# Inter-chunk output term of the SSD scan computed in token-major layout with split F32R matmuls; decay factors kept on chip; SBUF tiles rearranged to make room

A Trainium2 kernel in Tile, reviewed for correctness before it was run.

## The reference

~~~python
import math
import jax, jax.numpy as jnp
from jax import lax
import numpy as np
D_MODEL = 1024
BATCH = 1
SEQ = 128
DEPTH = 1
DEC_BATCH = 1
DEC_SEQ = 1024
PAST_LEN = 128
GRID_W = 64
F_WIDTH = D_MODEL
F_GROUPS = 4
F_GROUP_W = F_WIDTH // F_GROUPS
D_INNER = 2 * D_MODEL
SSD_HEAD_DIM = 64
SSD_HEADS = D_INNER // SSD_HEAD_DIM
SSD_GROUPS = 8
D_STATE = 128
CONV_K = 3
CONV_DIM = D_INNER + 2 * SSD_GROUPS * D_STATE
CHUNK = 128
EPS = 1e-6
IN_WIDTH = 2 * F_WIDTH + D_INNER + CONV_DIM + 2 * SSD_HEADS + 2 * D_MODEL
kernel_name = "hybrid_fnet_ssd_prefix_diffusion_step"
def rmsnorm(x, w):
    xf = x.astype(jnp.float32)
    y = xf * lax.rsqrt(jnp.mean(xf * xf, axis=-1, keepdims=True) + EPS)
    return y.astype(x.dtype) * w
def grouped_rmsnorm(x, w, groups):
    shp = x.shape
    xf = x.astype(jnp.float32).reshape(shp[:-1] + (groups, shp[-1] // groups))
    y = xf * lax.rsqrt(jnp.mean(xf * xf, axis=-1, keepdims=True) + EPS)
    return y.reshape(shp).astype(x.dtype) * w
def centred_dwconv(u, w, b):
    out = lax.conv_general_dilated(
        u, w[:, None, :].astype(u.dtype), window_strides=(1,),
        padding=[(CONV_K // 2, CONV_K // 2)],
        dimension_numbers=("NWC", "WIO", "NWC"),
        feature_group_count=u.shape[-1])
    return out + b
def fourier_mix(u, on_grid):
    bt, L, _ = u.shape
    uf = u.astype(jnp.float32)
    if on_grid:
        rows = L // GRID_W
        uf = uf.reshape(bt, rows, GRID_W, F_GROUPS, F_GROUP_W)
        axes = (1, 2, 4)
    else:
        uf = uf.reshape(bt, L, F_GROUPS, F_GROUP_W)
        axes = (1, 3)
    out = jnp.fft.fftn(uf, axes=axes, norm="ortho").real
    return out.reshape(bt, L, F_WIDTH).astype(u.dtype)
def ssd_scan(x, dt, a, b_mat, c_mat, init_state):
    bt, L, H, P = x.shape
    G, N = b_mat.shape[-2], b_mat.shape[-1]
    R = H // G
    nc = L // CHUNK
    xf = x.astype(jnp.float32)
    dtf = dt.astype(jnp.float32)
    xdt = (xf * dtf[..., None]).reshape(bt, nc, CHUNK, G, R, P)
    bc = b_mat.astype(jnp.float32).reshape(bt, nc, CHUNK, G, N)
    cc = c_mat.astype(jnp.float32).reshape(bt, nc, CHUNK, G, N)
    da = (dtf * a.astype(jnp.float32)).reshape(bt, nc, CHUNK, G, R).transpose(0, 3, 4, 1, 2)
    acs = jnp.cumsum(da, axis=-1)
    seg = acs[..., :, None] - acs[..., None, :]
    tri = jnp.tril(jnp.ones((CHUNK, CHUNK), dtype=bool))
    lmat = jnp.exp(jnp.where(tri, seg, -jnp.inf))
    y_diag = jnp.einsum("bclgn,bcsgn,bgrcls,bcsgrp->bclgrp", cc, bc, lmat, xdt)
    decay_states = jnp.exp(acs[..., -1:] - acs)
    chunk_states = jnp.einsum("bcsgn,bgrcs,bcsgrp->bcgrpn", bc, decay_states, xdt)
    chunk_decay = jnp.exp(acs[..., -1])
    def step(s, inp):
        cs, cd = inp
        return s * cd[..., None, None] + cs, s
    s0 = init_state.astype(jnp.float32).reshape(bt, G, R, P, N)
    final, states_in = lax.scan(step, s0, (jnp.moveaxis(chunk_states, 1, 0), jnp.moveaxis(chunk_decay, 3, 0)))
    states_in = jnp.moveaxis(states_in, 0, 1)
    y_off = jnp.einsum("bclgn,bcgrpn,bgrcl->bclgrp", cc, states_in, jnp.exp(acs))
    y = (y_diag + y_off).reshape(bt, L, H, P).astype(x.dtype)
    return y, final.reshape(bt, H, P, N)
def bidir_ssd(xs, dt_f, dt_b, a_f, a_b, b_mat, c_mat, init_f, init_b):
    flip = lambda t: jnp.flip(t, axis=1)
    y_f, s_f = ssd_scan(xs, dt_f, a_f, b_mat, c_mat, init_f)
    y_b, s_b = ssd_scan(flip(xs), flip(dt_b), a_b, flip(b_mat), flip(c_mat), init_b)
    return y_f + flip(y_b), s_f, s_b
def trunk_layer(x, cond, init_f, init_b, on_grid, ada_w, ada_b, pre_w, post_w, w_in, conv_w, conv_b,
                dtb_f, dtb_b, alog_f, alog_b, d_skip, ssd_norm_w, fnet_w, w_branch_f, w_branch_s, w_out):
    bt, L, _ = x.shape
    ada = jax.nn.silu(cond) @ ada_w + ada_b
    shift, scale, gate = jnp.split(ada[:, None, :], 3, axis=-1)
    h = rmsnorm(x, pre_w) * (1.0 + scale) + shift
    p = h @ w_in
    cuts = np.cumsum([F_WIDTH, F_WIDTH, D_INNER, CONV_DIM, SSD_HEADS, SSD_HEADS, D_MODEL])
    u_f, g_f, z, xbc, dt_f, dt_b, mg_f, mg_s = jnp.split(p, cuts, axis=-1)
    f_out = ((fourier_mix(u_f, on_grid) @ fnet_w) * jax.nn.silu(g_f)) @ w_branch_f
    xbc = jax.nn.silu(centred_dwconv(xbc, conv_w, conv_b))
    xs, b_mat, c_mat = jnp.split(xbc, [D_INNER, D_INNER + SSD_GROUPS * D_STATE], axis=-1)
    xs = xs.reshape(bt, L, SSD_HEADS, SSD_HEAD_DIM)
    b_mat = b_mat.reshape(bt, L, SSD_GROUPS, D_STATE)
    c_mat = c_mat.reshape(bt, L, SSD_GROUPS, D_STATE)
    dtf = jax.nn.softplus(dt_f.astype(jnp.float32) + dtb_f)
    dtb = jax.nn.softplus(dt_b.astype(jnp.float32) + dtb_b)
    a_f = -jnp.exp(alog_f.astype(jnp.float32))
    a_b = -jnp.exp(alog_b.astype(jnp.float32))
    y, s_f, s_b = bidir_ssd(xs, dtf, dtb, a_f, a_b, b_mat, c_mat, init_f, init_b)
    y = (y + xs * d_skip[:, None]).reshape(bt, L, D_INNER)
    y = grouped_rmsnorm(y * jax.nn.silu(z), ssd_norm_w, SSD_GROUPS)
    s_out = y @ w_branch_s
    merged = jax.nn.sigmoid(mg_f) * f_out + jax.nn.sigmoid(mg_s) * s_out
    o = merged @ w_out
    return x + gate * rmsnorm(o, post_w), s_f, s_b
def setup_inputs(seed: int = 0) -> dict:
    key = jax.random.key(seed)
    ks = jax.random.split(key, 26)
    nrm = lambda k, shape, s: jax.random.normal(k, shape, jnp.float32) * s
    def dt_bias(k):
        u = jax.random.uniform(k, (DEPTH, SSD_HEADS), jnp.float32)
        dt0 = jnp.exp(u * (math.log(0.1) - math.log(0.001)) + math.log(0.001))
        return dt0 + jnp.log(-jnp.expm1(-dt0))
    st_shape = (DEC_BATCH, DEPTH, SSD_HEADS, SSD_HEAD_DIM, D_STATE)
    return {
        "x_prompt": nrm(ks[0], (BATCH, SEQ, D_MODEL), 1.0),
        "x_sample": nrm(ks[1], (DEC_BATCH, DEC_SEQ, D_MODEL), 1.0),
        "c": nrm(ks[2], (DEC_BATCH, D_MODEL), 1.0),
        "state_ssd_fwd": nrm(ks[3], st_shape, 0.05),
        "state_ssd_bwd": nrm(ks[4], st_shape, 0.05),
        "c_ctx": nrm(ks[5], (D_MODEL,), 1.0),
        "ada_w": nrm(ks[6], (DEPTH, D_MODEL, 3 * D_MODEL), 0.5 * D_MODEL ** -0.5),
        "ada_b": nrm(ks[7], (DEPTH, 3 * D_MODEL), 0.02),
        "pre_norm_w": 1.0 + nrm(ks[8], (DEPTH, D_MODEL), 0.1),
        "post_norm_w": 1.0 + nrm(ks[9], (DEPTH, D_MODEL), 0.1),
        "w_in": nrm(ks[10], (DEPTH, D_MODEL, IN_WIDTH), D_MODEL ** -0.5),
        "conv_w": nrm(ks[11], (DEPTH, CONV_K, CONV_DIM), CONV_K ** -0.5),
        "conv_b": nrm(ks[12], (DEPTH, CONV_DIM), 0.02),
        "dt_bias_fwd": dt_bias(ks[13]),
        "dt_bias_bwd": dt_bias(ks[14]),
        "a_log_fwd": jnp.log(jax.random.uniform(ks[15], (DEPTH, SSD_HEADS), jnp.float32, 1.0, 16.0)),
        "a_log_bwd": jnp.log(jax.random.uniform(ks[16], (DEPTH, SSD_HEADS), jnp.float32, 1.0, 16.0)),
        "d_skip": 1.0 + nrm(ks[17], (DEPTH, SSD_HEADS), 0.1),
        "ssd_norm_w": 1.0 + nrm(ks[18], (DEPTH, D_INNER), 0.1),
        "fnet_w": nrm(ks[19], (DEPTH, F_WIDTH, F_WIDTH), F_WIDTH ** -0.5),
        "w_branch_f": nrm(ks[20], (DEPTH, F_WIDTH, D_MODEL), F_WIDTH ** -0.5),
        "w_branch_s": nrm(ks[21], (DEPTH, D_INNER, D_MODEL), D_INNER ** -0.5),
        "w_out": nrm(ks[22], (DEPTH, D_MODEL, D_MODEL), D_MODEL ** -0.5),
    }
def reference(x_prompt, x_sample, c, state_ssd_fwd, state_ssd_bwd, c_ctx, ada_w, ada_b, pre_norm_w,
              post_norm_w, w_in, conv_w, conv_b, dt_bias_fwd, dt_bias_bwd, a_log_fwd, a_log_bwd, d_skip,
              ssd_norm_w, fnet_w, w_branch_f, w_branch_s, w_out):
    ctx_cond = c_ctx[None, :]
    zero_state = jnp.zeros((x_prompt.shape[0], SSD_HEADS, SSD_HEAD_DIM, D_STATE), jnp.float32)
    xp = x_prompt
    xl = x_sample
    new_f = []
    new_b = []
    for i in range(DEPTH):
        lw = (ada_w[i], ada_b[i], pre_norm_w[i], post_norm_w[i], w_in[i], conv_w[i], conv_b[i],
              dt_bias_fwd[i], dt_bias_bwd[i], a_log_fwd[i], a_log_bwd[i], d_skip[i], ssd_norm_w[i],
              fnet_w[i], w_branch_f[i], w_branch_s[i], w_out[i])
        xp, sf, sb = trunk_layer(xp, ctx_cond, zero_state, zero_state, False, *lw)
        new_f.append(sf)
        new_b.append(sb)
        xl, _, _ = trunk_layer(xl, c, state_ssd_fwd[:, i], state_ssd_bwd[:, i], True, *lw)
    new_state_ssd_fwd = jnp.stack(new_f, axis=1)
    new_state_ssd_bwd = jnp.stack(new_b, axis=1)
    return (xp, xl, new_state_ssd_fwd, new_state_ssd_bwd)
_drawn_inputs = setup_inputs
def setup_inputs(seed=0):
    import zlib
    import numpy as np
    out = dict(_drawn_inputs(seed))
    spreads = {}
    factors = {}
    for name, (base, spread) in spreads.items():
        noise = np.random.default_rng([zlib.crc32(name.encode()), seed]).standard_normal(out[name].shape)
        drawn = base * np.exp(spread * noise) if base else spread * noise
        out[name] = __import__('jax').numpy.asarray(drawn.astype(out[name].dtype))
    for name, factor in factors.items():
        out[name] = (out[name] * factor).astype(out[name].dtype)
    return out
~~~

## The kernel before

This version passed the check below.

Parts that the change does not touch are left out, as marked.

~~~python
import math
from collections import defaultdict
from contextlib import ExitStack
import numpy as np
import concourse.bass as bass
import concourse.tile as tile
from concourse import mybir
from concourse.masks import make_identity
from concourse._compat import with_exitstack
F32 = mybir.dt.float32
F32R = mybir.dt.float32r
AF = mybir.ActivationFunctionType
ALU = mybir.AluOpType
PSUM = bass.MemoryType.PSUM
DRAM = bass.MemoryType.DRAM
P = 128
DM = 1024
LC, LL = 128, 1024
T = LC + LL
KT = DM // P
TH = 384
NG = 8
EPS = 1e-6
NCH = T // P
GATES = (1, 2, 2, 2, 2, 2, 1, 1)
HC, HP = LC // 2 + 2, 33
FO = 2 * HP + 7 * 64
EW = HC + FO
NR = 126
REGULAR = [(r, c) for r in (1, 2, 3) for c in range(32)] + [(r, c) for r in (0, 4) for c in range(1, 16)]
SPECIAL = [(0, 0), (0, 16), (4, 0), (4, 16)]
PAIRS = {(0, 0, 0): (0, 1), (0, 0, 1): (0, 2), (0, 1, 0): (0, 1), (0, 1, 1): (0, 3),
         (1, 0, 1): (1, 3), (1, 1, 0): (2, 3), (1, 1, 1): (1, 2)}
E0, E1 = 258 + HC, 256
PADW = T + 3
U0, GF0, Z0, XS0, B0, C0, DT0, MF0, MS0 = 0, 8, 16, 32, 48, 56, 64, 65, 73
DTT = (2, 12, 40)
AHEAD = {(0, 0): ("a0", "m0", "a1"), (0, 2): ("m1",), (0, 4): ("a2",), (1, 1): ("m2",), (1, 3): ("a3",),
         (1, 5): ("m3",), (2, 2): ("a4",), (2, 5): ("m4",), (3, 2): ("a5",), (3, 5): ("m5",), (4, 2): ("a6",),
         (4, 5): ("m6",), (5, 2): ("a7",), (5, 5): ("m7",)}
AHEAD = {at_: [(f[0], int(f[1])) for f in fs] for at_, fs in AHEAD.items()}
# ... lines 42 to 44 left out
def tile_step(ctx, tc, a, o):
    nc = tc.nc
    ctx.enter_context(tc.manual_schedule(engines={mybir.EngineType.PE}))
    V, S, G, PE = nc.vector, nc.scalar, nc.gpsimd, nc.tensor
    def f32(ap):
# ... lines 50 to 56 left out
    def ts(out, in0, s1, op0, s2=None, op1=None):
        if s2 is None:
            V.tensor_scalar(out, in0, s1, None, op0=op0)
        else:
            V.tensor_scalar(out, in0, s1, s2, op0=op0, op1=op1)
    def split(hi, lo, src, cast=None):
        (cast or S.copy)(hi, src)
        tt(lo, src, f32(hi), ALU.subtract)
    def rsqrt(outs, ins, bias, scale):
        for out, in_ in zip(outs, ins):
            act(out, in_, AF.Ln, bias=bias, scale=scale)
        for out in outs:
            act(out, out, AF.Exp, scale=-0.5)
    def mm3(ps, lhs, rhs, first, last):
        PE.matmul(ps, lhs[0], rhs[0], start=first, stop=False)
        PE.matmul(ps, lhs[0], rhs[1], start=False, stop=False)
        PE.matmul(ps, lhs[1], rhs[0], start=False, stop=last)
    def pool(name, bufs=1, **kw):
        return tc.tile_pool(name=name, bufs=bufs, reuse_waits="tile", **kw)
    cp = ctx.enter_context(pool("cp"))
    wp = ctx.enter_context(pool("wp", 2))
    bigA = ctx.enter_context(pool("bigA", 8))
    dp = ctx.enter_context(tc.tile_pool(name="dp", bufs=1, space=DRAM))
# ... lines 80 to 83 left out
    gq = right.enter_context(pool("gq", 6, side="right"))
    def gt_(name, n=TH + 1):
        return gq.tile([P, TH + 2], F32, tag="gt", name=name)[:, 0:n]
    def gps(name):
        return pg.tile([P, 512], F32, tag="g", name=name)
    d_acs = dp.tile([NCH, 64, P], F32, name="d_acs")
    d_eac = dp.tile([NCH, 64, P], F32, name="d_eac")
    d_dec = dp.tile([64, 8], F32, name="d_dec")
    d_ex = dp.tile([4, 4, DM], F32, name="d_ex")
    d_ev = dp.tile([4, 4, DM], F32, name="d_ev")
    d_gf = dp.tile([8, P, T], F32, name="d_gf")
    d_mf = dp.tile([8, P, T], F32, name="d_mf")
    d_ms = dp.tile([8, P, T], F32, name="d_ms")
    d_y = dp.tile([16, P, T], F32, name="d_y")
    d_acc = dp.tile([8, P, T], F32, name="d_acc")
    d_gp = dp.tile([2, DM], F32, name="d_gp")
    ident = cp.tile([P, P], F32, name="ident")
    make_identity(nc, ident)
    ones = cp.tile([P, P], F32, name="ones")
    V.memset(ones, 1.0)
    onesr = cp.tile([P, P], F32R, name="onesr")
    V.tensor_copy(onesr, ones)
    eps1 = cp.tile([P, 1], F32, name="eps1")
    V.memset(eps1, EPS)
    eps4 = cp.tile([P, 1], F32, name="eps4")
    V.memset(eps4, 4 * EPS)
    conv = cp.tile([P, 32, 4], F32, name="conv")
    dcol = cp.tile([P, 16], F32, name="dcol")
    nwcol = cp.tile([P, 16], F32, name="nwcol")
    mods = cp.tile([P, KT, 2, 2], F32, name="mods")
    rcol = cp.tile([P, 10], F32, name="rcol")
# ... lines 115 to 128 left out
    def load_w(src, name, cast=None):
        wl = wp.tile([P, 8, P], F32R, tag="wl", name=f"wl_{name}")
        wh = wp.tile([P, 8, P], F32R, tag="wh", name=f"wh_{name}")
        wr = wp.tile([P, 8, P], F32, tag="wr", name=f"wr_{name}")
        nc.sync.dma_start(wr, src)
        split(wh, wl, wr, cast)
        return wh, wl
    def kmm(ps, w, rhs, k, sl):
        mm3(ps, (w[0][:, k, :], w[1][:, k, :]), (rhs[k][:, 0, sl], rhs[k][:, 1, sl]), k == 0, k == KT - 1)
    clock = [0]
    events = defaultdict(list)
    def at(step, *ticks):
        for t in ticks:
            events[clock[0] + t].append(step)
    def settle(upto):
        for t in sorted(t for t in events if t <= upto):
            for step in events.pop(t):
                next(step, None)
    def tick():
        clock[0] += 1
        settle(clock[0])
    def gemm(src, rhs, name, pl=None):
        w = load_w(src, name)
        for t in range(3):
            ps = (pl or pm).tile([P, 512], F32, tag="mm", name=f"mm_{name}_{t}")
            for k in range(KT):
                kmm(ps[:, :TH], w, rhs, k, slice(t * TH, (t + 1) * TH))
                if k % 2 and k < KT - 1:
                    tick()
            yield t, ps[:, :TH]
            tick()
    def gemm_k(ws, rhs, pss, ahead=None):
        for k in range(KT):
            for n, (w, ps) in enumerate((w, p) for w, p3 in zip(ws, pss) for p in p3):
                if ahead:
                    ahead(k, n)
                sl = slice(n % 3 * TH, (n % 3 + 1) * TH)
                for i, (u, v) in enumerate(((0, 0), (1, 0), (0, 1))):
                    PE.matmul(ps[:, :TH], w[u][:, k, :], rhs[k][:, v, sl], start=k == 0 and i == 0,
                              stop=k == KT - 1 and i == 2)
        return [[(t, p3[t][:, :TH]) for t in range(3)] for p3 in pss]
    def big(name):
        return bigA.tile([P, 4 * EW], F32R, tag="A", name=name)
    hT = [big(f"hT{k}")[:, 0 : 2 * T].rearrange("p (i t) -> p i t", i=2) for k in range(KT)]
    sc = cp.tile([P, KT, 32], F32, name="sc")
    with pool("sp") as sp:
        xt = []
        for k in range(KT):
            x = sp.tile([P, T], F32, tag="xt", name=f"xt{k}", bufs=8)
            nc.sync.dma_start(x, a["xT"][:, k])
            xt.append(x)
        cT = sp.tile([P, KT, 2], F32, name="cT")
        nc.sync.dma_start(cT, a["condT"])
        adab = sp.tile([P, 2, KT, 2], F32, name="adab")
        nc.sync.dma_start(adab, a["adab"])
        prew = sp.tile([P, KT, 2], F32, name="prew")
        nc.sync.dma_start(prew, a["prew"])
        u = sp.tile([P, KT, 2], F32, name="u")
        ts(u, cT, 0.5, ALU.mult)
        th = sp.tile([P, KT, 2], F32, name="th")
# ... lines 189 to 192 left out
        thirds = [slice(t * TH, (t + 1) * TH) for t in range(3)]
        ps_s = [gps(f"ps_s{t}") for t in range(3)]
        for k in range(0, KT, 2):
            sq = [sp.tile([P, T], F32, tag="sq", name=f"sq{k + i}", bufs=5) for i in range(2)]
            act(sq[0], xt[k], AF.Square)
            for sl in ([slice(0, T)] if k < KT - 2 else thirds):
                act(sq[1][:, sl], xt[k + 1][:, sl], AF.Square)
                tt(sq[0][:, sl], sq[0][:, sl], sq[1][:, sl], ALU.add)
            for t, sl in enumerate(thirds):
                PE.matmul(ps_s[t][:, :TH], ones, sq[0][:, sl], start=k == 0, stop=k == KT - 2)
        first = [load_w(a["w_in"][gates[i][0]], f"g{gates[i][0]}", V.tensor_copy) for i in range(2)]
        rstd = sp.tile([P, T], F32, name="rstd")
        rsqrt([rstd[:, t * TH : (t + 1) * TH] for t in range(3)], [p_[:, :TH] for p_ in ps_s], eps1, 1.0 / DM)
        aw = []
        for j in range(KT):
            w = sp.tile([P, KT, 2, P], F32, tag="aw", name=f"aw{j}", bufs=4)
# ... lines 209 to 215 left out
        def ada(j):
            ps = gps(f"ps_a{j}")
            for k in range(4):
                for q in range(4):
# ... lines 220 to 222 left out
            arows[j] = sp.tile([P, P], F32, tag="arow", name=f"arow{j}", bufs=2)
            (V.tensor_copy if j == 0 else S.copy)(arows[j], ps[:, 0:P])
        def modulated(j):
            ps = gps(f"ps_t{j}")
            PE.transpose(ps[:, 0:P], arows[j], ident)
            col_ = mods[:, j]
            tv = ps[:, 0:P].rearrange("p (h q m) -> p h q m", h=2, q=2)
# ... lines 230 to 237 left out
        def ahead(k, n):
            for f, j in AHEAD.get((k, n), ()):
                (ada if f == "a" else modulated)(j)
        pss = [[pm.tile([P, 512], F32, tag="mm", name=f"mm_g0_{t}") for t in range(3)],
               [gps(f"mm_g1_{t}") for t in range(3)]]
        perm = sp.tile([P, 10, P], F32, tag="aw", name="perm", bufs=4)
        G.memset(perm, 1.0)
        rg = rstd[:, LC:].rearrange("p (r c) -> p r c", c=64)
        for j in range(8):
            a8, b32 = j // 2 % 2 * 8, j % 2 * 32
            for n0, r0, nr, c0, nc_ in ((0, 1, 3, 0, 32), (96, 0, 1, 1, 15), (111, 4, 1, 1, 15)):
                dst = perm[:, j, n0 : n0 + nr * nc_].rearrange("p (r c) -> p r c", c=nc_)
                if j < 4:
                    G.tensor_copy(dst, rg[:, r0 + a8 : r0 + a8 + nr, c0 + b32 : c0 + b32 + nc_])
                    continue
                rows = [-(r + a8) % 16 for r in range(r0, r0 + nr)]
                cols = [-(c + b32) % 64 for c in range(c0, c0 + nc_)]
                rs_ = slice(rows[0], rows[-1] - 1 if rows[-1] else None, -1)
                if cols[0] == 0:
                    G.tensor_copy(dst[:, :, 0:1], rg[:, rs_, 0:1])
                    dst, cols = dst[:, :, 1:], cols[1:]
                G.tensor_copy(dst, rg[:, rs_, cols[0] : cols[-1] - 1 if cols[-1] else None : -1])
        G.tensor_copy(perm[:, 8], rstd[:, 0:LC])
        for n in range(4):
# ... lines 262 to 264 left out
        for it in gemm_k(first, hT, pss, ahead):
            gate_out(gates.pop(0), it)
        ps = gps("ps_r")
        for j in range(10):
            PE.matmul(ps[:, j : j + 1], perm[:, j], ident[:, 0:1], start=True, stop=True)
        V.tensor_copy(rcol, ps[:, 0:10])
    def dt_phase(buf, w, kwN, decB):
        dtc = cp.tile([P, 3], F32, name="dtc")
        nc.sync.dma_start(dtc, a["dtc"])
        tot = cp.tile([P, 5], F32, name="tot")
        dec = cp.tile([64, 8], F32, name="dec")
        act(dtc[:, 2:3], dtc[:, 1:2], AF.Exp)
        xall, eall = buf[:, 0 : 5 * P], buf[:, 5 * P : 10 * P]
        G.memset(xall[64:P, 4 * P :], 0.0)
        wr = wp.tile([P, 8, P], F32, tag="wr", name="wr_dt")[:, :, 0:64]
        nc.sync.dma_start(wr, a["w_in"][DT0][:, :, 0:64])
        split(w[:, :, 0:64], w[:, :, 64:P], wr)
        for t in range(3):
            sl = slice(t * TH, (t + 1) * TH)
            ps = pm.tile([P, 512], F32, tag="mm", name=f"mm_dt_{t}")[:, 0:TH]
            for k in range(KT):
                for i in range(2):
                    PE.matmul(ps, w[:, k], hT[k][:, i, sl], start=k == i == 0, stop=k == KT - 1 and i == 1)
                if k % 4 == 3:
                    tick()
            for half, c0, c1 in (((0, 0, 3),), ((0, 3, 5), (1, 5, 6)), ((1, 6, 9),))[t]:
                p0, p1 = slice(half * 64, half * 64 + 64), slice(64 - half * 64, P - half * 64)
                dst = xall[p0, (c0 - 5 * half) * P : (c1 - 5 * half) * P]
                src = slice((c0 - 3 * t) * P, (c1 - 3 * t) * P)
                act(dst, ps[p1, src], AF.Identity, bias=dtc[p1, 0:1])
                tt(dst, dst, ps[p0, src], ALU.add)
        def part(k0, k1):
            n = k1 - k0
            sl = slice(k0 * P, k1 * P)
            x_ = xall[:, sl]
            y_, r_, s_, p_ = (gt_(f"dt{k0}{i}", n * P) for i in range(4))
            act(y_, x_, AF.Abs)
            act(y_, y_, AF.Exp, scale=-1.0)
            ts(r_, y_, 0.5, ALU.mult, 1.0, ALU.add)
            V.reciprocal(r_, r_)
            stt(s_, y_, 0.5, r_, ALU.mult, ALU.mult)
            act(s_, s_, AF.Square)
            ts(p_, s_, 1.0 / 15, ALU.mult)
            for c in (13, 11, 9, 7, 5, 3):
                stt(p_, p_, 1.0 / c, s_, ALU.add, ALU.mult)
            stt(r_, p_, 1.0, r_, ALU.add, ALU.mult)
            ts(s_, x_, 0.0, ALU.max)
            act(p_, s_, AF.Exp, scale=-1.0)
            tt(y_, y_, r_, ALU.mult)
            tt(y_, y_, s_, ALU.add)
            tt(r_, r_, p_, ALU.mult)
            tt(r_, r_, s_, ALU.add)
            act(r_, r_, AF.Ln)
            stt(x_, x_, 0.0, r_, ALU.min, ALU.add)
            ts(y_, y_, dtc[:, 2:3], ALU.mult, -1.0, ALU.mult)
            V.memset(p_, 1.0)
            sv = s_.rearrange("p (c l) -> p c l", l=P)
            for h0 in (0, 64):
                fw, bw = slice(h0, h0 + 32), slice(h0 + 32, h0 + 64)
                for c0 in range(0, n * P, P):
                    cf, cb = slice(c0, c0 + P), slice(c0 + P - 1, c0 - 1 if c0 else None, -1)
                    V.tensor_tensor_scan(s_[fw, cf], p_[fw, cf], y_[fw, cf], 0.0, op0=ALU.mult, op1=ALU.add)
                    V.tensor_tensor_scan(s_[bw, cb], p_[bw, cb], y_[bw, cb], 0.0, op0=ALU.mult, op1=ALU.add)
                V.tensor_copy(tot[fw, k0:k1].unsqueeze(2), sv[fw, :, P - 1 : P])
                V.tensor_copy(tot[bw, k0:k1].unsqueeze(2), sv[bw, :, 0:1])
            act(y_, s_, AF.Exp)
            for h0, c0, c1 in ((0, k0, k1), (64, 5 + k0, min(5 + k1, NCH))):
                for dst, src in ((d_acs, s_), (d_eac, y_)):
                    nc.sync.dma_start(dst[c0:c1].rearrange("c q l -> q c l"),
                                      src.rearrange("p (c l) -> p c l", l=P)[h0 : h0 + 64, 0 : c1 - c0])
            tt(x_, x_, s_, ALU.subtract)
            tt(p_.rearrange("p (c l) -> p c l", l=P), x_.rearrange("p (c l) -> p c l", l=P),
               tot[:, k0:k1].unsqueeze(2).broadcast_to([P, n, P]), ALU.add)
            act(eall[:, sl], p_, AF.Exp)
            if k1 == 5:
                act(dec[0:32, 0:4], tot[0:32, 1:5], AF.Exp)
                act(dec[0:32, 4:8], tot[64:96, 0:4], AF.Exp)
                act(dec[32:64, 0:4], tot[96:P, 3::-1], AF.Exp)
                act(dec[32:64, 4:8], tot[32:64, 4:0:-1], AF.Exp)
                nc.sync.dma_start(d_dec, dec)
                for h in range(2):
                    for j in range(2):
                        nc.sync.dma_start(decB.rearrange("p (x q) k -> p q x k", q=4)[:, 2 * j + h],
                                          d_dec.rearrange("(x q) k -> q x k", q=4)[2 * h + j].partition_broadcast(P))
            yield
        at(part(0, 2), DTT[0])
        at(part(2, 5), DTT[1])
        at(dt_natural(xall, eall, kwN), DTT[2])
    def dt_natural(xall, eall, kwN):
        for k0, k1 in ((0, 2), (2, 5)):
            for w, src in enumerate((xall, eall)):
                ps = gps(f"dtt{k0}{w}")
                for k in range(k0, k1):
                    PE.transpose(ps[:, (k - k0) * P : (k - k0 + 1) * P], src[:, k * P : (k + 1) * P], ident)
                pv = ps[:, 0 : (k1 - k0) * P].rearrange("p (c h q) -> p h c q", h=2, q=64)
                for h, c0, c1 in ((0, k0, k1), (1, 5 + k0, min(5 + k1, NCH))):
                    V.tensor_copy(kwN[:, c0:c1, w * 64 : w * 64 + 64], pv[:, h, 0 : c1 - c0])
        yield
    def gate_rows(pl, ps):
        ab = pl.tile([P, 2, 512], F32, name="abg")
        nc.sync.dma_start(ab, a["abg"])
        k2 = pl.tile([P, 64], F32, name="k2")
        nc.sync.dma_start(k2, a["k_sum"])
        for k in range(4):
            ws = []
            for i in range(2):
                w = pl.tile([P, DM], F32, tag="wg", name=f"wg{k}{i}", bufs=2)
                nc.sync.dma_start(w, a["ada_g"][k + 4 * i])
                ws.append(w)
            yield
            for q in range(4):
                PE.matmul(ps[0][q * 32 : q * 32 + 32, :], sc[:, k + 4 * (q // 2), :],
                          ws[q // 2][:, (q % 2) * 512 : (q % 2) * 512 + 512],
                          start=k == 0, stop=k == 3, tile_position=(0, q * 32))
        tt(ab[:, 0], ps[0], ab[:, 0], ALU.add)
        yield
        PE.matmul(ps[1][0:64], k2, ab[:, 0], start=True, stop=True)
        tt(ab[0:64, 0], ps[1][0:64], ab[0:64, 1], ALU.mult)
        for q in range(2):
            nc.sync.dma_start(d_gp[:, q * 512 : q * 512 + 512], ab[q * 32 : q * 32 + 2, 0])
        yield
    with pool("sd") as sd, pool("ss") as ss, pool("sx", side="right") as sx:
        kwN = sd.tile([P, NCH, P], F32, name="kwN")
        decB = sd.tile([P, 64, 8], F32, name="decB")
        decv = decB.rearrange("p (d g h) k -> p d g h k", d=2, g=NG)
        kwv = kwN.rearrange("p c (w d g h) -> p c w d g h", w=2, d=2, g=NG)
        knv, wsv = kwv[:, :, 0], kwv[:, :, 1]
        cr = [ss.tile([P, PADW + 1], F32, name=f"cr{i}") for i in range(2)]
        for t_ in cr:
            G.memset(t_, 0.0)
        crn = [0]
        dt_phase(ss.tile([P, NCH, 256], F32, tag="xb", name="dtx").rearrange("p c q -> p (c q)"),
                 ss.tile([P, 8, P], F32R, tag="ct", name="w_dt"), kwN, decB)
        gate(3)
        def evac_pad(dst, t, ps, fn):
            if t == 0:
                fn(dst[:, 1 : 1 + LC], ps[:, 0:LC])
                fn(dst[:, 130 : 130 + TH - LC], ps[:, LC:TH])
            else:
                c0 = 2 + t * TH
                fn(dst[:, c0 : c0 + TH], ps)
        def conv_silu(chunk, cidx, dst, name):
            r = cr[crn[0] % 2]
            crn[0] += 1
            for t, ps in gemm(a["w_in"][chunk], hT, name):
                evac_pad(r, t, ps, S.copy)
            w = conv[:, cidx]
            n = PADW - 1
# ... lines 413 to 417 left out
            stt(dst[:, 1 : 1 + n], r[:, 1 : 1 + n], 1.0, dst[:, 1 : 1 + n], ALU.add, ALU.mult)
        def tr_b(g, c0, bt, bn):
            n = min(4, NCH - c0)
            ps = gps(f"tb{g}_{c0}")
            for i in range(n):
                PE.transpose(ps[:, i * P : (i + 1) * P], bt[:, col(c0 + i) : col(c0 + i) + P], ident)
            pv = ps[:, 0 : n * P].rearrange("p (c q) -> p c q", q=P)
            S.copy(bn[:, 0, c0 : c0 + n], pv)
            tt(bn[:, 1, c0 : c0 + n], pv, f32(bn[:, 0, c0 : c0 + n]), ALU.subtract)
            yield
        def tr_x(g, c0, xs, xb):
            n = min(2, NCH - c0)
            ps = gps(f"tr{g}_{c0}")
            for i in range(n):
                for j in range(2):
                    PE.transpose(ps[:, (2 * i + j) * P : (2 * i + j + 1) * P],
                                 xs[:, j, col(c0 + i) : col(c0 + i) + P], ident)
            S.copy(xb[:, c0 : c0 + n, :], ps[:, 0 : n * 256].rearrange("p (c q) -> p c q", q=256))
            yield
        def skip(g, xs):
            for j in range(2):
                act(xs[:, j, 1:PADW], xs[:, j, 1:PADW], AF.Identity, scale=dcol[:, 2 * g + j : 2 * g + j + 1])
            yield
        def states(g, k, xb, bn, sts):
            cf, cb = (0, 0) if k < 0 else (1 + k, 8 - k)
            xw = ss.tile([P, 2, 256], F32, tag="xw", name=f"xw{g}_{k}", bufs=1)
            xhl = ss.tile([P, 2, 2, 256], F32R, tag="e", name=f"xhl{g}_{k}", bufs=3)
            xh, xl = xhl[:, 0], xhl[:, 1]
            for d, c in ((0, cf), (1, cb)):
                tt(xw[:, d].rearrange("p (j h q) -> p j h q", j=2, h=2), xb[:, c].rearrange("p (j h q) -> p j h q", j=2, h=2),
                   wsv[:, c, d, g, :].rearrange("p (h j) -> p j h", h=2).unsqueeze(3).broadcast_to([P, 2, 2, 64]), ALU.mult)
            split(xh, xl, xw)
            yield
            ps = gps(f"st{g}_{k}")
            if k < 0:
                mm3(ps, (bn[:, 0, 0], bn[:, 1, 0]), [x.rearrange("p d q -> p (d q)") for x in (xh, xl)], True, True)
                so = ss.tile([P, 1024], F32, tag="ab", name=f"so{g}", bufs=2)[:, 0:512]
                S.copy(so, ps)
                nc.sync.dma_start(o["sout"][g], so)
                return
            st = sts[0]
            for d, c in ((0, cf), (1, cb)):
                mm3(ps[:, d * 256 : d * 256 + 256], (bn[:, 0, c], bn[:, 1, c]), (xh[:, d], xl[:, d]), True, True)
            tt(st[:, k + 1].rearrange("p d (h q) -> p d h q", h=4), st[:, k].rearrange("p d (h q) -> p d h q", h=4),
               decv[:, :, g, :, k].unsqueeze(3).broadcast_to([P, 2, 4, 64]), ALU.mult)
            sv = st[:, k + 1].rearrange("p d q -> p (d q)")
            tt(sv, sv, ps, ALU.add)
        def outputs(g, c, bt, ct, xs, xb, st):
            cc = slice(col(c), col(c) + P)
            ab = ss.tile([P, 2, 4, P], F32, tag="ab", name=f"ab{g}_{c}", bufs=2)
            nc.sync.dma_start(ab.rearrange("p d h l -> p d (h l)"),
                              d_acs[c].rearrange("(d g q) l -> g d (q l)", d=2, g=NG)[g].partition_broadcast(P))
            if c > 0:
                ea = ss.tile([P, 2, 2, P], F32, tag="ea", name=f"ea{g}_{c}", bufs=3)
                for r0 in range(2):
                    nc.sync.dma_start(ea[r0 * 64 : r0 * 64 + 64].rearrange("p d j l -> p d (j l)"),
                                      d_eac[c].rearrange("(d g h j) l -> g h d (j l)", d=2, g=NG, h=2)[g, r0].partition_broadcast(64))
            e = ss.tile([P, 2, 4, P], F32, tag="e", name=f"e{g}_{c}", bufs=3)
            G.affine_select(e[:, 0], ab[:, 0], [[0, 4], [1, P]], ALU.is_ge, -1e30, base=0, channel_multiplier=-1)
            G.affine_select(e[:, 1], ab[:, 1], [[0, 4], [-1, P]], ALU.is_ge, -1e30, base=0, channel_multiplier=1)
            for d in range(2):
                for h in range(4):
                    act(e[:, d, h], e[:, d, h], AF.Exp, bias=knv[:, c, d, g, h : h + 1])
            tt(e[:, 0], e[:, 0], e[:, 1], ALU.add)
            yield
            pcb = gps(f"cb{g}_{c}")
            PE.matmul(pcb[:, 0:P], bt[:, cc], ct[:, cc], start=True, stop=True)
            tt(e[:, 0], e[:, 0], pcb[:, 0:P].unsqueeze(1).broadcast_to([P, 4, P]), ALU.mult)
            yield
            if c > 0:
                po = gps(f"po{g}_{c}")
                for d, k in ((0, c - 1), (1, 8 - c)):
                    for j in range(2):
                        PE.matmul(po[:, (2 * d + j) * P : (2 * d + j + 1) * P], st[:, k, d, j * P : j * P + P],
                                  ct[:, cc], start=True, stop=True)
                tt(ea, po.rearrange("p (d j l) -> p d j l", d=2, j=2), ea, ALU.mult)
                G.tensor_tensor(ea[:, 0], ea[:, 0], ea[:, 1], op=ALU.add)
            py = gps(f"y{g}_{c}")
            for j in range(2):
                for h in (2 * j, 2 * j + 1):
                    r0 = (h % 2) * 64
                    PE.matmul(py[r0 : r0 + 64, j * P : j * P + P], xb[:, c, h * 64 : h * 64 + 64], e[:, 0, h % 2 * 2 + j],
                              start=True, stop=True, tile_position=(0, r0))
            tt(xs[:, :, cc], xs[:, :, cc], py[:, 0 : 2 * P].rearrange("p (j l) -> p j l", j=2), ALU.add)
            if c > 0:
                tt(xs[:, :, cc], xs[:, :, cc], ea[:, 0], ALU.add)
        def gated(t, x, zt):
            for w0, w1, z0 in ((1, 1 + LC, 0), (2 + LC, 2 + TH, LC)) if t == 0 else ((2 + t * TH, 2 + t * TH + TH, 0),):
                tt(x[:, w0:w1], x[:, w0:w1], zt[:, z0 : z0 + w1 - w0], ALU.mult)
            yield
        def norm(g, t, xs, pss):
            sls = [slice(1 + t * 386, min(1 + (t + 1) * 386, PADW)) for t in range(3)]
            sl = sls[t]
            n = sl.stop - sl.start
            q0, q1 = gt_(f"q0{g}{t}", n), gt_(f"q1{g}{t}", n)
            act(q0, xs[:, 0, sl], AF.Square)
            act(q1, xs[:, 1, sl], AF.Square)
            tt(q0, q0, q1, ALU.add)
            qh, ql = (gq.tile([P, TH + 2], F32R, tag="gt", name=f"q{i}{g}{t}")[:, 0:n] for i in "hl")
            split(qh, ql, q0)
            yield
            ps = gps(f"ns{g}{t}")[:, 0:n]
            PE.matmul(ps, onesr, qh, start=True, stop=False)
            PE.matmul(ps, onesr, ql, start=False, stop=True)
            pss.append(ps)
            if t < 2:
                return
            rs = [gt_(f"rs{g}{t}", sl.stop - sl.start) for t, sl in enumerate(sls)]
            rsqrt(rs, pss, eps4, 1.0 / 256)
            for t, sl in enumerate(sls):
                for j in range(2):
                    stt(xs[:, j, sl], xs[:, j, sl], nwcol[:, 2 * g + j : 2 * g + j + 1], rs[t], ALU.mult, ALU.mult)
            for j in range(2):
                nc.sync.dma_start(d_y[2 * g + j][:, 0:LC], xs[:, j, 1 : 1 + LC])
                nc.sync.dma_start(d_y[2 * g + j][:, LC:T], xs[:, j, 130 : 130 + LL])
        for g in range(NG):
            bt = ss.tile([P, PADW + 1], F32, tag="bt", name=f"bt{g}")
            ct = ss.tile([P, PADW + 1], F32, tag="ct", name=f"ct{g}")
            xs = sx.tile([P, 2, PADW + 1], F32, tag="xs", name=f"xs{g}")
            xb = ss.tile([P, NCH, 256], F32, tag="xb", name=f"xb{g}")
            bn = ss.tile([P, 2, NCH, P], F32R, tag="bn", name=f"bn{g}")
            sts = []
            conv_silu(B0 + g, g, bt, f"b{g}")
            for i, c0 in enumerate((0, 4, 8)):
                at(tr_b(g, c0, bt, bn), 16 + i)
            for j in range(2):
                conv_silu(XS0 + 2 * g + j, 16 + 2 * g + j, xs[:, j], f"x{g}{j}")
            for i, c0 in enumerate((0, 2, 4, 6, 8)):
                at(tr_x(g, c0, xs, xb), 11 + i)
            at(skip(g, xs), 16)
            for k in range(-1, 7):
                at(states(g, k, xb, bn, sts), 17 + 3 * k, 21 + 3 * k)
            conv_silu(C0 + g, 8 + g, ct, f"c{g}")
            st = ss.tile([P, 8, 2, 256], F32, tag="st", name=f"st{g}")
            sts.append(st)
            nc.sync.dma_start(st[:, 0], a["s0"][g])
            for i, c in enumerate((0, 4, 5, 3, 6, 2, 7, 1, 8)):
                t = 20 + 3 * i
                at(outputs(g, c, bt, ct, xs, xb, st), t - 6, t - 3, t)
            done = clock[0] + t
            gate(GATES[g])
            for j in range(2):
                for t, ps in gemm(a["w_in"][Z0 + 2 * g + j], hT, f"z{g}{j}"):
                    zt = gt_(f"zt{g}{j}{t}", TH)
                    act(zt, ps, AF.Tanh, scale=0.5)
                    stt(zt, zt, 1.0, ps, ALU.add, ALU.mult)
                    at(gated(t, xs[:, j], zt), max(0, done - clock[0]) + 1)
            pss = []
            t0 = max(0, done - clock[0]) + 2
            for t in range(3):
                at(norm(g, t, xs, pss), t0 + 3 * t, t0 + 4 + 3 * t)
        gate(2)
        settle(clock[0] + 99)
    with ExitStack() as c2:
        fz_, fr_, fq_ = ExitStack(), ExitStack(), ExitStack()
        fz, fr = fz_.enter_context(pool("fz")), fr_.enter_context(pool("fr"))
        fc = fz.tile([P, 2, P], F32, name="fc")
        nc.sync.dma_start(fc, a["k_fc"])
        cs128 = fz.tile([P, 2, HC], F32, name="cs128")
        nc.sync.dma_start(cs128, a["k_cs128"])
        csg = fz.tile([P, 2, FO], F32, name="csg")
        nc.sync.dma_start(csg, a["k_csg"])
        csx = fz.tile([2, 130], F32, name="csx")
        nc.sync.dma_start(csx, a["k_csx"])
        def folded(name):
            return fz.tile([P, DM], F32, tag="fo", name=name, bufs=5)
        xs = folded("xs")[0:16]
        nc.sync.dma_start(xs, a["xs"])
        xf = [fr.tile([P, DM], F32, tag="xf", name=f"xf{j}", bufs=8) for j in range(8)]
        for j in (0, 4, 1, 5, 2, 6, 3, 7):
            nc.gpsimd.dma_start(xf[j], a["xf"][j])
        xc = fr.tile([P, DM], F32, name="xc")
        nc.gpsimd.dma_start(xc, a["x"][0:P])
        ts(xs, xs, rcol[0:16, 9:10], ALU.mult)
        nc.sync.dma_start(d_ex.rearrange("n o c -> (n o) c"), xs)
        special = folded("ex")[0:32]
        ex = special[:, 0:512].rearrange("p (n j) -> p n j", j=P)
# ... lines 595 to 602 left out
        xe = fz.tile([2, DM], F32, name="xe")
# ... lines 604 to 628 left out
        dcs = fz.tile([P, KT, 2], F32, name="dcs")
        ts(dcs[:, :, 0:1], mods[:, :, 0, 1:2], 1.0, ALU.mult)
        ts(dcs[:, :, 1:2], mods[:, :, 0, 0:1], math.sqrt(128 / 256) / 2, ALU.mult)
        ny = fz.tile([P, KT, 44], F32, name="ny")
# ... lines 633 to 636 left out
        def pps(name):
            return pp.tile([P, 512], F32, tag="mm", name=name)
        eh = [big(f"eh{k}").rearrange("p (i h x) -> p i h x", i=2, h=2) for k in range(KT)]
        def tok_dft(k, i):
# ... lines 641 to 659 left out
            if i == 0:
# ... lines 661 to 665 left out
                dc = fz.tile([P, 2], F32, tag="dc", name=f"dc{k}", bufs=2)
# ... lines 667 to 671 left out
        def freq_w(g):
            wu = fz.tile([P, 3, DM], F32, tag="wu", name=f"wu{g}", bufs=2)
# ... lines 674 to 676 left out
            w = [[wp.tile([P, KT, P], F32R, tag=f"w{h}", name=f"w{h}_f{g}{i}") for h in "hl"] for i in range(2)]
# ... lines 678 to 701 left out
        def freq(g, i, w):
# ... lines 703 to 707 left out
            t_ = eop.tile([P, 2, EW], F32R, tag="eo", name=f"eo{g}{i}")
# ... lines 709 to 716 left out
        m1 = fe.tile([P, 3], F32, name="m1")
# ... lines 718 to 723 left out
        nyr, nyw = fe.tile([12, EW], F32R, name="nyr"), fe.tile([12, DM], F32R, name="nyw")
# ... lines 725 to 734 left out
        nw = fe.tile([P, KT, 44], F32R, name="nw")
# ... lines 736 to 756 left out
        with pool("fg") as fg, pool("fn") as fn, pool("fv", 2) as fv:
            f1 = []
            rows = gate_rows(fg, [pps(f"ps_g{i}") for i in range(2)])
            for f in range(8):
                if f > 1:
                    next(rows, None)
                raw = wp.tile([P, 4, 2, P], F32, tag="wr", name=f"fr{f}")
                wc = fe.tile([P, 4, P], F32, tag="wc", name=f"wc{f}")
                wl = wp.tile([P, 2, 4, P], F32R, tag="wl", name=f"fl{f}")
                wh = wp.tile([P, 2, 4, P], F32R, tag="wh", name=f"fh{f}")
# ... lines 767 to 771 left out
                vg = fv.tile([P, T], F32, tag="vg", name=f"vg{f}")
                nc.sync.dma_start(vg, d_gf[f])
                f1t = big(f"f1_{f}")[:, 0 : 2 * T].rearrange("p (i t) -> p i t", i=2)
                sm = fn.tile([P, 2, EW], F32, tag="sm", name=f"sm{f}")
                for c0, n in ((0, HC + 2 * HP + 128), (HC + 2 * HP + 128, 320)):
# ... lines 777 to 784 left out
                    bs = fn.tile([P, 320], F32, tag="bs", name=f"bs{f}{c0}", bufs=2)[:, 0:n]
# ... lines 786 to 800 left out
        with pool("br") as br:
            def branch(src, rhs, gate_d, name, add, last, ahead=None):
                res = []
                for d in range(8):
                    if ahead:
                        ahead(d)
                    gl = br.tile([P, T], F32, tag="gl", name=f"gl_{name}{d}", bufs=4)
                    nc.sync.dma_start(gl, gate_d[d])
                    if add:
                        pv = br.tile([P, T], F32, tag="gl", name=f"pv_{name}{d}", bufs=4)
                        nc.sync.dma_start(pv, d_acc[d])
                    if last:
                        mt = bigB.tile([P, 2, T], F32R, tag="B", name=f"mg{d}")
# ... lines 814 to 819 left out
                    for t, ps in it:
# ... lines 821 to 826 left out
                        ac = br.tile([P, TH], F32, tag="ac", name=f"ac_{name}{d}{t}", bufs=2)
# ... lines 828 to 832 left out
            def load_y(tile_, i):
                t_ = tile_(f"y{i}")
                yr = br.tile([P, T], F32, tag="gl", name=f"yr{i}", bufs=4)
# ... lines 836 to 839 left out
            branch(lambda d: a["wbf"][d], f1, d_mf, "bf", False, False, lambda d: yA.append(load_y(lambda n: bigB.tile([P, 2, T], F32R, tag="B", name=n), d)))
# ... lines 841 to 843 left out
        with pool("fo") as fo:
            gp = fo.tile([P, 2, DM], F32, name="gp")
            nc.sync.dma_start(gp, d_gp.partition_broadcast(P))
            wo = []
            for k in range(KT):
                w = big(f"wo{k}")[:, 0 : 2 * DM].rearrange("p (i d) -> p i d", i=2)
                wr = wp.tile([P, DM], F32, tag="wr", name=f"wor{k}")
# ... lines 851 to 853 left out
            for tks in ((0, 1), (2, 3), (4,), (5,), (6,), (7,), (8,)):
# ... lines 855 to 857 left out
                for tk in tks:
                    xr = fo.tile([P, DM], F32, tag="xr", name=f"xr{tk}", bufs=2)
# ... lines 860 to 870 left out
                for i, tk in enumerate(tks):
                    ssum = fo.tile([P, 3], F32, tag="ssum", name=f"ssum{tk}", bufs=2)
                    ot = fo.tile([P, DM], F32, tag="ot", name=f"ot{tk}", bufs=2)
                    rs = fo.tile([P, 1], F32, tag="rs", name=f"rs{tk}", bufs=2)
                    for q, (c0, n) in enumerate(cols):
                        sl = slice(c0, c0 + n)
                        sq = fo.tile([P, 512], F32, tag="sq", name=f"sq{tk}{q}", bufs=2)
# ... lines 878 to 887 left out
def layout(i):
    A = {k: np.asarray(v) for k, v in i.items()}
# ... lines 890 to 972 left out
OUTS = {"y": (T, DM), "sout": (NG, P, 512)}
def kernel(**inputs):
# ... lines 975 to 979 left out
    ins = {k: nc.dram_tensor(f"in_{k}", v.shape, F32, kind="ExternalInput").ap() for k, v in arrays.items()}
    outs = {k: nc.dram_tensor(f"out_{k}", s, F32, kind="ExternalOutput").ap() for k, s in OUTS.items()}
# ... lines 982 to 989 left out
~~~

## The change

The carried-state part of each chunk's output moves from four fp32 matmuls to one three-pass hi/lo F32R product of width 512, with tokens on the partitions. The exponentiated decay then becomes a per-partition factor, so it is transposed once into `evN` and the DRAM round trip through `d_eac` with its broadcast loads goes away. A fourth step in `outputs` transposes the result back and adds it to `xs`. The state weights are stored in channel order and mirrored chunk order so that one vector instruction covers both directions, and `xw`, `ea` and `ones` are re-homed to pay for the new buffers.

~~~diff
--- before.py
+++ after.py
@@ -86,9 +86,8 @@
         return gq.tile([P, TH + 2], F32, tag="gt", name=name)[:, 0:n]
     def gps(name):
         return pg.tile([P, 512], F32, tag="g", name=name)
     d_acs = dp.tile([NCH, 64, P], F32, name="d_acs")
-    d_eac = dp.tile([NCH, 64, P], F32, name="d_eac")
     d_dec = dp.tile([64, 8], F32, name="d_dec")
     d_ex = dp.tile([4, 4, DM], F32, name="d_ex")
     d_ev = dp.tile([4, 4, DM], F32, name="d_ev")
     d_gf = dp.tile([8, P, T], F32, name="d_gf")
@@ -98,12 +97,9 @@
     d_acc = dp.tile([8, P, T], F32, name="d_acc")
     d_gp = dp.tile([2, DM], F32, name="d_gp")
     ident = cp.tile([P, P], F32, name="ident")
     make_identity(nc, ident)
-    ones = cp.tile([P, P], F32, name="ones")
-    V.memset(ones, 1.0)
     onesr = cp.tile([P, P], F32R, name="onesr")
-    V.tensor_copy(onesr, ones)
     eps1 = cp.tile([P, 1], F32, name="eps1")
     V.memset(eps1, EPS)
     eps4 = cp.tile([P, 1], F32, name="eps4")
     V.memset(eps4, 4 * EPS)
@@ -171,8 +167,11 @@
         return bigA.tile([P, 4 * EW], F32R, tag="A", name=name)
     hT = [big(f"hT{k}")[:, 0 : 2 * T].rearrange("p (i t) -> p i t", i=2) for k in range(KT)]
     sc = cp.tile([P, KT, 32], F32, name="sc")
     with pool("sp") as sp:
+        ones = sp.tile([P, P], F32, name="ones")
+        V.memset(ones, 1.0)
+        V.tensor_copy(onesr, ones)
         xt = []
         for k in range(KT):
             x = sp.tile([P, T], F32, tag="xt", name=f"xt{k}", bufs=8)
             nc.sync.dma_start(x, a["xT"][:, k])
@@ -267,15 +266,15 @@
         ps = gps("ps_r")
         for j in range(10):
             PE.matmul(ps[:, j : j + 1], perm[:, j], ident[:, 0:1], start=True, stop=True)
         V.tensor_copy(rcol, ps[:, 0:10])
-    def dt_phase(buf, w, kwN, decB):
+    def dt_phase(buf, w, kwN, evN, decB):
         dtc = cp.tile([P, 3], F32, name="dtc")
         nc.sync.dma_start(dtc, a["dtc"])
         tot = cp.tile([P, 5], F32, name="tot")
         dec = cp.tile([64, 8], F32, name="dec")
         act(dtc[:, 2:3], dtc[:, 1:2], AF.Exp)
-        xall, eall = buf[:, 0 : 5 * P], buf[:, 5 * P : 10 * P]
+        xall, eall, yall = (buf[:, i * P : (i + 5) * P] for i in (0, 5, 10))
         G.memset(xall[64:P, 4 * P :], 0.0)
         wr = wp.tile([P, 8, P], F32, tag="wr", name="wr_dt")[:, :, 0:64]
         nc.sync.dma_start(wr, a["w_in"][DT0][:, :, 0:64])
         split(w[:, :, 0:64], w[:, :, 64:P], wr)
@@ -326,13 +325,12 @@
                     V.tensor_tensor_scan(s_[fw, cf], p_[fw, cf], y_[fw, cf], 0.0, op0=ALU.mult, op1=ALU.add)
                     V.tensor_tensor_scan(s_[bw, cb], p_[bw, cb], y_[bw, cb], 0.0, op0=ALU.mult, op1=ALU.add)
                 V.tensor_copy(tot[fw, k0:k1].unsqueeze(2), sv[fw, :, P - 1 : P])
                 V.tensor_copy(tot[bw, k0:k1].unsqueeze(2), sv[bw, :, 0:1])
-            act(y_, s_, AF.Exp)
+            act(yall[:, sl], s_, AF.Exp)
             for h0, c0, c1 in ((0, k0, k1), (64, 5 + k0, min(5 + k1, NCH))):
-                for dst, src in ((d_acs, s_), (d_eac, y_)):
-                    nc.sync.dma_start(dst[c0:c1].rearrange("c q l -> q c l"),
-                                      src.rearrange("p (c l) -> p c l", l=P)[h0 : h0 + 64, 0 : c1 - c0])
+                nc.sync.dma_start(d_acs[c0:c1].rearrange("c q l -> q c l"),
+                                  s_.rearrange("p (c l) -> p c l", l=P)[h0 : h0 + 64, 0 : c1 - c0])
             tt(x_, x_, s_, ALU.subtract)
             tt(p_.rearrange("p (c l) -> p c l", l=P), x_.rearrange("p (c l) -> p c l", l=P),
                tot[:, k0:k1].unsqueeze(2).broadcast_to([P, n, P]), ALU.add)
             act(eall[:, sl], p_, AF.Exp)
@@ -348,18 +346,25 @@
                                           d_dec.rearrange("(x q) k -> q x k", q=4)[2 * h + j].partition_broadcast(P))
             yield
         at(part(0, 2), DTT[0])
         at(part(2, 5), DTT[1])
-        at(dt_natural(xall, eall, kwN), DTT[2])
-    def dt_natural(xall, eall, kwN):
+        at(dt_natural((xall, eall, yall), kwN, evN), DTT[2])
+    def dt_natural(alls, kwN, evN):
         for k0, k1 in ((0, 2), (2, 5)):
-            for w, src in enumerate((xall, eall)):
+            for w, src in enumerate(alls):
                 ps = gps(f"dtt{k0}{w}")
                 for k in range(k0, k1):
                     PE.transpose(ps[:, (k - k0) * P : (k - k0 + 1) * P], src[:, k * P : (k + 1) * P], ident)
                 pv = ps[:, 0 : (k1 - k0) * P].rearrange("p (c h q) -> p h c q", h=2, q=64)
                 for h, c0, c1 in ((0, k0, k1), (1, 5 + k0, min(5 + k1, NCH))):
-                    V.tensor_copy(kwN[:, c0:c1, w * 64 : w * 64 + 64], pv[:, h, 0 : c1 - c0])
+                    if w == 0:
+                        V.tensor_copy(kwN[:, c0:c1, 0:64], pv[:, h, 0 : c1 - c0])
+                        continue
+                    for c in range(c0, c1):
+                        for d, n in ((0, c), (1, c if w == 2 else (NCH - c) % NCH)):
+                            q0 = 64 * (w == 1) + 32 * d
+                            S.copy((kwN if w == 1 else evN)[:, n, q0 : q0 + 32].rearrange("p (g j h) -> p g j h", j=2, h=2),
+                                   pv[:, h, c - c0, 32 * d : 32 * d + 32].rearrange("p (g h j) -> p g j h", h=2, j=2))
         yield
     def gate_rows(pl, ps):
         ab = pl.tile([P, 2, 512], F32, name="abg")
         nc.sync.dma_start(ab, a["abg"])
@@ -388,14 +393,16 @@
         decB = sd.tile([P, 64, 8], F32, name="decB")
         decv = decB.rearrange("p (d g h) k -> p d g h k", d=2, g=NG)
         kwv = kwN.rearrange("p c (w d g h) -> p c w d g h", w=2, d=2, g=NG)
         knv, wsv = kwv[:, :, 0], kwv[:, :, 1]
+        evN = sd.tile([P, NCH, 64], F32, name="evN")
+        evv = evN.rearrange("p c (d g h) -> p c d g h", d=2, g=NG)
         cr = [ss.tile([P, PADW + 1], F32, name=f"cr{i}") for i in range(2)]
         for t_ in cr:
             G.memset(t_, 0.0)
         crn = [0]
         dt_phase(ss.tile([P, NCH, 256], F32, tag="xb", name="dtx").rearrange("p c q -> p (c q)"),
-                 ss.tile([P, 8, P], F32R, tag="ct", name="w_dt"), kwN, decB)
+                 ss.tile([P, 8, P], F32R, tag="ct", name="w_dt"), kwN, evN, decB)
         gate(3)
         def evac_pad(dst, t, ps, fn):
             if t == 0:
                 fn(dst[:, 1 : 1 + LC], ps[:, 0:LC])
@@ -439,14 +446,14 @@
                 act(xs[:, j, 1:PADW], xs[:, j, 1:PADW], AF.Identity, scale=dcol[:, 2 * g + j : 2 * g + j + 1])
             yield
         def states(g, k, xb, bn, sts):
             cf, cb = (0, 0) if k < 0 else (1 + k, 8 - k)
-            xw = ss.tile([P, 2, 256], F32, tag="xw", name=f"xw{g}_{k}", bufs=1)
+            xw = ss.tile([P, 2, 256], F32, tag="ea", name=f"xw{g}_{k}", bufs=2)
             xhl = ss.tile([P, 2, 2, 256], F32R, tag="e", name=f"xhl{g}_{k}", bufs=3)
             xh, xl = xhl[:, 0], xhl[:, 1]
-            for d, c in ((0, cf), (1, cb)):
-                tt(xw[:, d].rearrange("p (j h q) -> p j h q", j=2, h=2), xb[:, c].rearrange("p (j h q) -> p j h q", j=2, h=2),
-                   wsv[:, c, d, g, :].rearrange("p (h j) -> p j h", h=2).unsqueeze(3).broadcast_to([P, 2, 2, 64]), ALU.mult)
+            xc2 = xb[:, 0:1].broadcast_to([P, 2, 256]) if k < 0 else xb[:, cf : cb + (1 if cb > cf else -1) : cb - cf]
+            tt(xw.rearrange("p d (h q) -> p d h q", h=4), xc2.rearrange("p d (h q) -> p d h q", h=4),
+               wsv[:, cf, :, g].unsqueeze(3).broadcast_to([P, 2, 4, 64]), ALU.mult)
             split(xh, xl, xw)
             yield
             ps = gps(f"st{g}_{k}")
             if k < 0:
@@ -466,13 +473,8 @@
             cc = slice(col(c), col(c) + P)
             ab = ss.tile([P, 2, 4, P], F32, tag="ab", name=f"ab{g}_{c}", bufs=2)
             nc.sync.dma_start(ab.rearrange("p d h l -> p d (h l)"),
                               d_acs[c].rearrange("(d g q) l -> g d (q l)", d=2, g=NG)[g].partition_broadcast(P))
-            if c > 0:
-                ea = ss.tile([P, 2, 2, P], F32, tag="ea", name=f"ea{g}_{c}", bufs=3)
-                for r0 in range(2):
-                    nc.sync.dma_start(ea[r0 * 64 : r0 * 64 + 64].rearrange("p d j l -> p d (j l)"),
-                                      d_eac[c].rearrange("(d g h j) l -> g h d (j l)", d=2, g=NG, h=2)[g, r0].partition_broadcast(64))
             e = ss.tile([P, 2, 4, P], F32, tag="e", name=f"e{g}_{c}", bufs=3)
             G.affine_select(e[:, 0], ab[:, 0], [[0, 4], [1, P]], ALU.is_ge, -1e30, base=0, channel_multiplier=-1)
             G.affine_select(e[:, 1], ab[:, 1], [[0, 4], [-1, P]], ALU.is_ge, -1e30, base=0, channel_multiplier=1)
             for d in range(2):
@@ -482,26 +484,36 @@
             yield
             pcb = gps(f"cb{g}_{c}")
             PE.matmul(pcb[:, 0:P], bt[:, cc], ct[:, cc], start=True, stop=True)
             tt(e[:, 0], e[:, 0], pcb[:, 0:P].unsqueeze(1).broadcast_to([P, 4, P]), ALU.mult)
+            if c > 0:
+                sh = ss.tile([P, 2, 640], F32R, tag="sh", name=f"sh{g}_{c}")
+                b0, b1 = 2 * c - 2, 17 - 2 * c
+                q = 1 if b1 > b0 else -1
+                sv = st.rearrange("p k d q -> p (k d) q")[:, b0 : b1 + q : b1 - b0]
+                split(sh[:, 0, 512:], sh[:, 1, 512:], ct[:, cc])
+                split(*(sh[:, i, 0:512].rearrange("p (d q) -> p d q", d=2) for i in range(2)), sv)
             yield
             if c > 0:
                 po = gps(f"po{g}_{c}")
-                for d, k in ((0, c - 1), (1, 8 - c)):
-                    for j in range(2):
-                        PE.matmul(po[:, (2 * d + j) * P : (2 * d + j + 1) * P], st[:, k, d, j * P : j * P + P],
-                                  ct[:, cc], start=True, stop=True)
-                tt(ea, po.rearrange("p (d j l) -> p d j l", d=2, j=2), ea, ALU.mult)
+                mm3(po, (sh[:, 0, 512:], sh[:, 1, 512:]), (sh[:, 0, 0:512], sh[:, 1, 0:512]), True, True)
+                ea = ss.tile([P, 2, 256], F32, tag="ea", name=f"ea{g}_{c}", bufs=2)
+                tt(ea.rearrange("p d (h q) -> p d h q", h=4), po.rearrange("p (d h q) -> p d h q", d=2, h=4),
+                   evv[:, c, :, g].unsqueeze(3).broadcast_to([P, 2, 4, 64]), ALU.mult)
                 G.tensor_tensor(ea[:, 0], ea[:, 0], ea[:, 1], op=ALU.add)
             py = gps(f"y{g}_{c}")
             for j in range(2):
                 for h in (2 * j, 2 * j + 1):
                     r0 = (h % 2) * 64
                     PE.matmul(py[r0 : r0 + 64, j * P : j * P + P], xb[:, c, h * 64 : h * 64 + 64], e[:, 0, h % 2 * 2 + j],
                               start=True, stop=True, tile_position=(0, r0))
             tt(xs[:, :, cc], xs[:, :, cc], py[:, 0 : 2 * P].rearrange("p (j l) -> p j l", j=2), ALU.add)
+            yield
             if c > 0:
-                tt(xs[:, :, cc], xs[:, :, cc], ea[:, 0], ALU.add)
+                pt = gps(f"yt{g}_{c}")
+                for j in range(2):
+                    PE.transpose(pt[:, j * P : j * P + P], ea[:, 0, j * P : j * P + P], ident)
+                tt(xs[:, :, cc], xs[:, :, cc], pt[:, 0 : 2 * P].rearrange("p (j l) -> p j l", j=2), ALU.add)
         def gated(t, x, zt):
             for w0, w1, z0 in ((1, 1 + LC, 0), (2 + LC, 2 + TH, LC)) if t == 0 else ((2 + t * TH, 2 + t * TH + TH, 0),):
                 tt(x[:, w0:w1], x[:, w0:w1], zt[:, z0 : z0 + w1 - w0], ALU.mult)
             yield
@@ -552,10 +564,10 @@
             sts.append(st)
             nc.sync.dma_start(st[:, 0], a["s0"][g])
             for i, c in enumerate((0, 4, 5, 3, 6, 2, 7, 1, 8)):
                 t = 20 + 3 * i
-                at(outputs(g, c, bt, ct, xs, xb, st), t - 6, t - 3, t)
-            done = clock[0] + t
+                at(outputs(g, c, bt, ct, xs, xb, st), t - 6, t - 3, t, t + 3)
+            done = clock[0] + t + 3
             gate(GATES[g])
             for j in range(2):
                 for t, ps in gemm(a["w_in"][Z0 + 2 * g + j], hT, f"z{g}{j}"):
                     zt = gt_(f"zt{g}{j}{t}", TH)
~~~

## The check

The check is the build for the chip, then a run in the instruction-level simulator with its race detector on. The run must end, and the outputs must be finite and agree with the reference within bounds. The ways it can end:

A. it passes
B. a data race: two accesses to the same memory (SBUF, PSUM or DRAM) that nothing orders, a PSUM bank conflict among them
C. a semaphore race: a wait that different increments can meet, or an increment or clear that is not ordered with a wait and can change what the wait sees
D. deadlock or hang: instructions wait on each other for ever, whether the build finds the cycle, the simulator stops, or the run times out
E. NaN or inf turns up in an output or on the way
F. wrong values: finite, but they differ from the reference by more than the check allows
G. a read of memory that was never written or still holds another tile's data, or an access out of bounds
H. the build refuses the kernel: no space, an operand or instruction that the hardware rules do not allow, or a check of the builder such as low-precision accumulation
I. the chip stops the program with an error

## The review, before the run

**Head order.** Heads are stored as (h j) and channels as (j h). The new copies read `"p (g h j) -> p g j h"` and write `(g j h)`, so `wsv` and `evv` are in channel order, matching `xb`, `st` and `po`. `knv` (w == 0) stays in (h j), which `e[:, 0, h % 2 * 2 + j]` still expects.

**Mirrored chunks.** For w == 1, d == 1 the slot is `(NCH - c) % NCH`. Reading slot cf = 1+k gives c = 8-k = cb, and slot 0 gives chunk 0. All nine slots of `kwN` and `evN` are written: chunks 0-4 from half 0, 5-8 from half 1.

**Slices.** `b0 = 2c-2` is (c-1, d=0) and `b1 = 17-2c` is (8-c, d=1).
- c=1: 0:16:15 gives 0, 15.
- c=4: 6:10:3 gives 6, 9.
- c=5: 8:6:-1 gives 8, 7.
- c=8: 14:0:-13 gives 14, 1.
- For `xb`, k=0 gives 1, 8 and k=6 gives 7, 2.

**State read moved a step earlier.** `sh` is split from `st` at t-3. One gemm is 12 ticks, so base1 = base0+12. The tightest case is c=4: it reads at base0+32, and `st[:, 4]` is written by k=3 at base0+30. Later chunks have more margin.

**`sh`, one slot.** At a shared tick the older output's step 3 was appended first, so its `mm3` precedes the next write. Both halves of all 640 columns are written before the read.

**`ea`, two slots shared with `xw`.** The last `xw` (k=6) is at base0+35 = base1+23, listed before the first `ea` (c=4) at the same tick. Each `xw` dies in its own step. Each `ea` is transposed before the next one is written, because step 4 of i precedes step 3 of i+1.

**Longer tail.** `done` is now base1+47. `gated` runs at `done`+1 and `norm` after it. With GATES=1 the last `norm` step is at base1+59. The next group's single-slot `xs` is first written after tick base1+60, so there is one tick to spare. With GATES=2 these are 60 against 72. The `bt` and `ct` reads end at base1+41.

**`gt` slots.** Six `zt` tiles hold all six until base1+48. After g=7, `gate(2)` may want one earlier. PE can still reach tick 47 inside the third output tile, because `gemm_k` shows that `pm` has at least three slots.

**PSUM.** `po` is one full bank. `pt` and `py` are consumed in the step that fills them. No vector instruction takes two PSUM inputs. The extra `dt_natural` banks are drained by ACT without depending on later PE work.

**`yall`.** Columns 10P to 15P of a 2304-column buffer fit, and all are written, the dummy chunk included. That buffer's `xb` slot is reused much later.

**Numerics.** `split` plus `mm3` is the scheme already used for states. The cumulative sums are non-positive, so their exponentials are bounded.

**SBUF space, the least trusted place.** Bytes per partition:
- `bigA` 74240, `wp` 24576, `gq` 9408
- visible `cp` tiles 3040
- `sd` 8960, `sx` 9248
- `ss` 83072, including `sh` 5120 and `ea` 4096

The sum is 212544. The Trainium skill's SBUF page puts usable space at about 208 KiB, which is 212992. That leaves a few hundred bytes, and keeping `ones` in `cp` would have exceeded it. Tiles in the omitted lines could upset this, but those lines look like loads and helper functions. A use of `ones` in omitted code after `sp` closes could also fail. Every visible later use is `onesr`, which is filled inside `sp` and lives in `cp`.

Chances: A 81%, B 1%, C 1%, D 4%, E 1%, F 4%, G 2%, H 6%, I 0%.

Forecast: A

## The result

The version passed the check. It also gave the right result on a Trainium2 chip.

## Why

The run passed and the chip gave the right result. It does not show which of the places below came near to failing, so the account of each rests on counts from the code. Every "would have" is not run.

**State read moved earlier.** `sv = st.rearrange(...)` is now read in step 2 of `outputs`, three ticks before the old read. A `gemm` gives 12 ticks, so the outputs clock starts 12 after the states clock. Chunk 4 is the tightest. It reads `st[:, 4]` at 12+20 = 32, and `states` with k=3 wrote it at 21+9 = 30. Placed in step 1 the read would fall at 29, ahead of its writer in code order. In group 0 that part of the tile would then be read before anything had been written to it.

**One `sh` slot.** Step 3 of one output and step 2 of the next fall on the same tick. `events[...].append(step)` keeps the order in which `at` was called, so the older output's `mm3(po, ...)` comes before the next `split`. The other order would make the split wait for a matmul that stands later in the code.

**Two `ea` slots shared with `xw`.** The last `xw` is at states tick 35, which is outputs tick 23, the tick of the first `ea`. The states were registered before the outputs, so `xw` comes first and is consumed by `split` in its own step. Each `ea` is transposed in step 4, which comes before the next output's step 3 on the same tick.

**Longer tail.** `done = clock[0] + t + 3` moved together with the added `t + 3`. `gated` therefore still follows the last addition to `xs`. With one gate per group, taken as 12 ticks, the last `norm` step is at 59, and the next `xs` is first written after tick 60. With the old `done`, `gated` could have run at 45, before chunk 8's last addition at 47: finite but wrong values.

**Mirrored order.** Slot `(NCH - c) % NCH` lets `wsv[:, cf, :, g]` carry chunk cf forward and chunk 8-k backward. `evN` uses plain `c`, because both directions of one output belong to one chunk. Using the mirror there too would have given wrong values everywhere except chunk 0, which does not read `evN`. The copies change (h j) to (j h), which matches the channel order. `knv` keeps the old order, as `e[:, 0, h % 2 * 2 + j]` needs.

**Slices with a negative step.** The smallest `b1` is 17-16 = 1, so the stop `b1 + q` is never below 0 and cannot wrap round. `cb` is at least 2 where its step is negative.

**Accumulation.** `mm3(po, ..., True, True)` is one group over a whole 512-column bank. No other group is open in that bank.

**Space.** The visible tiles come to 212544 bytes of the nominal 212992. Moving `ones` into `sp` and cutting `ea` from three slots plus `xw` to two shared slots gives back 4608 of the 7424 bytes that `evN` and `sh` take; the other 2816 come out of space that was free before. Had `ones` stayed in `cp`, it alone would pass the nominal limit on this count.

**Not settled.** The lines of `gate` are not printed, so 12 ticks per gate and its use of `gt` slots are inferred. Tiles in other left-out lines are not in the byte count. The size of the error in the outputs is not shown.

## On a chip

A simulator pass leaves open real timing and the state a chip starts in. The Trainium skill's PSUM page says that the written-bits persist from earlier kernels, and the code answers that for `po` with `mm3(po, ..., True, True)`, whose first matmul sets `start`. The reported chip run gave the right result, which closes the question for that run; nothing about speed is shown.

## The review in hindsight

The forecast was right. The deciding steps were the tick counts: "it reads at base0+32, and `st[:, 4]` is written by k=3 at base0+30" and "the older output's step 3 was appended first". They turned places where order matters into numbers and an order of list entries. The worked slices and the slot formula closed the risk of wrong values from the new indices.

One small flaw is real. "The next group's single-slot `xs` is first written after tick base1+60" depends on one gate taking 12 ticks. The review used that figure without saying that it was an inference. The margin there is a single tick, so the assumption mattered. The byte count was rightly marked as the least trusted place, with the left-out lines named as its weak point.

## What to carry to other kernels

When a read moves to an earlier step of a software pipeline, or a step is added at its end, recount both ends: the writer's tick against the new read, and the last use against the next trip's first write. Where two steps share a tick, find the order in which they were queued, because a single slot depends on it. When indices are mirrored so that one instruction serves two directions, work out the first, middle and last trip and check that no negative-step stop falls below zero. When new tiles are paid for by moving or merging old ones, add up the bytes and check that the old tile's last user lies inside its new pool.
